# Widening the low-order key operand of the attention score matmuls to all 128 partitions, with SBUF slots rebalanced between two tags

A Trainium2 kernel in Tile, reviewed for correctness before it was run.

## The reference

~~~python
import jax, jax.numpy as jnp
from jax import lax
import numpy as np
D_MODEL = 1024
BATCH = 1
SEQ = 512
DEPTH = 2
HEAD_DIM = 64
ATTN_WIDTH = D_MODEL // 2
CONV_WIDTH = D_MODEL - ATTN_WIDTH
N_ATTN_HEADS = ATTN_WIDTH // HEAD_DIM
N_CONV_GROUPS = CONV_WIDTH // HEAD_DIM
IN_PROJ_WIDTH = 3 * ATTN_WIDTH + 3 * CONV_WIDTH
CONV_K = 3
ROPE_DIM = HEAD_DIM // 4
ROPE_THETA = 500000.0
DILATED_BRANCHES = ((128, 1), (512, 4), (2048, 16))
FFN_HIDDEN = ((8 * D_MODEL // 3 + 255) // 256) * 256
RMS_EPS = 1e-6
NEG_INF = -1e30
kernel_name = "hybrid_dilated_attn_shortconv_encoder"
def rms_norm(x, g):
    xf = x.astype(jnp.float32)
    y = xf * lax.rsqrt(jnp.mean(xf * xf, axis=-1, keepdims=True) + RMS_EPS)
    return (y * g.astype(jnp.float32)).astype(x.dtype)
def rotary_tables(positions):
    inv_freq = ROPE_THETA ** (-jnp.arange(0, ROPE_DIM, 2, dtype=jnp.float32) / ROPE_DIM)
    ang = positions.astype(jnp.float32)[..., None] * inv_freq
    return jnp.cos(ang)[:, None], jnp.sin(ang)[:, None]
def apply_partial_rotary(t, cos, sin):
    tf = t.astype(jnp.float32)
    half = ROPE_DIM // 2
    t1 = tf[..., :half]
    t2 = tf[..., half:ROPE_DIM]
    out = jnp.concatenate([t1 * cos - t2 * sin, t2 * cos + t1 * sin, tf[..., ROPE_DIM:]], axis=-1)
    return out.astype(t.dtype)
def banded_attention(q, k, v, half):
    L, dh = q.shape[-2], q.shape[-1]
    lead = q.shape[:-2]
    nb = -(-L // half)
    lp = nb * half
    pad_q = [(0, 0)] * len(lead) + [(0, lp - L), (0, 0)]
    pad_kv = [(0, 0)] * len(lead) + [(half, lp - L + half), (0, 0)]
    qb = jnp.pad(q, pad_q).reshape(*lead, nb, half, dh).astype(jnp.float32)
    def windows(t):
        tb = jnp.pad(t, pad_kv).reshape(*lead, nb + 2, half, dh).astype(jnp.float32)
        return jnp.concatenate([tb[..., :-2, :, :], tb[..., 1:-1, :, :], tb[..., 2:, :, :]], axis=-2)
    kw = windows(k)
    vw = windows(v)
    s = jnp.einsum('...nqd,...nkd->...nqk', qb, kw) * (dh ** -0.5)
    qi = jnp.arange(nb)[:, None] * half + jnp.arange(half)[None, :]
    ki = jnp.arange(nb)[:, None] * half + jnp.arange(3 * half)[None, :] - half
    valid = (jnp.abs(qi[:, :, None] - ki[:, None, :]) <= half) & ((ki >= 0) & (ki < L))[:, None, :]
    s = jnp.where(valid, s, NEG_INF)
    lse = jax.nn.logsumexp(s, axis=-1)
    p = jnp.exp(s - lse[..., None])
    o = jnp.einsum('...nqk,...nkd->...nqd', p, vw)
    o = o.reshape(*lead, lp, dh)[..., :L, :]
    lse = lse.reshape(*lead, lp)[..., :L]
    return o, lse
def dilated_mixture_attention(q, k, v):
    b, h, s, dh = q.shape
    outs, lses = [], []
    for window, dil in DILATED_BRANCHES:
        L = s // dil
        half = window // (2 * dil)
        def by_residue(t):
            return t.reshape(b, h, L, dil, dh).swapaxes(2, 3)
        o, lse = banded_attention(by_residue(q), by_residue(k), by_residue(v), half)
        outs.append(o.swapaxes(2, 3).reshape(b, h, s, dh))
        lses.append(lse.swapaxes(2, 3).reshape(b, h, s))
    w = jax.nn.softmax(jnp.stack(lses, axis=0), axis=0)
    o = jnp.sum(w[..., None] * jnp.stack(outs, axis=0), axis=0)
    return o.astype(q.dtype)
def short_conv(u, w):
    c = u.shape[-1]
    return lax.conv_general_dilated(
        u, w.reshape(CONV_K, 1, c).astype(u.dtype), window_strides=(1,),
        padding=[(CONV_K // 2, CONV_K // 2)], dimension_numbers=('NWC', 'WIO', 'NWC'),
        feature_group_count=c)
def setup_inputs(seed: int = 0) -> dict:
    key = jax.random.key(seed)
    ks = jax.random.split(key, 16)
    f32 = jnp.float32
    def gain(k, shape):
        return 1.0 + 0.02 * jax.random.normal(k, shape, f32)
    x = jax.random.normal(ks[0], (BATCH, SEQ, D_MODEL), f32)
    offsets = jax.random.randint(ks[1], (BATCH, 1), 0, 1024, dtype=jnp.int32)
    positions = (jnp.arange(SEQ, dtype=jnp.int32)[None, :] + offsets).astype(jnp.int32)
    return {
        "x": x,
        "positions": positions,
        "pre_mix_norm": gain(ks[2], (DEPTH, D_MODEL)),
        "w_in": jax.random.normal(ks[3], (DEPTH, D_MODEL, IN_PROJ_WIDTH), f32) * D_MODEL ** -0.5,
        "conv_w": jax.random.normal(ks[4], (DEPTH, CONV_K, CONV_WIDTH), f32) * CONV_K ** -0.5,
        "attn_out_norm": gain(ks[5], (DEPTH, ATTN_WIDTH)),
        "conv_out_norm": gain(ks[6], (DEPTH, CONV_WIDTH)),
        "w_out": jax.random.normal(ks[7], (DEPTH, D_MODEL, D_MODEL), f32) * D_MODEL ** -0.5,
        "post_mix_norm": gain(ks[8], (DEPTH, D_MODEL)),
        "pre_ffn_norm": gain(ks[9], (DEPTH, D_MODEL)),
        "w_gate_up": jax.random.normal(ks[10], (DEPTH, D_MODEL, 2 * FFN_HIDDEN), f32) * D_MODEL ** -0.5,
        "w_down": jax.random.normal(ks[11], (DEPTH, FFN_HIDDEN, D_MODEL), f32) * FFN_HIDDEN ** -0.5,
        "post_ffn_norm": gain(ks[12], (DEPTH, D_MODEL)),
    }
def reference(x, positions, pre_mix_norm, w_in, conv_w, attn_out_norm, conv_out_norm,
              w_out, post_mix_norm, pre_ffn_norm, w_gate_up, w_down, post_ffn_norm):
    b, s, _ = x.shape
    cos, sin = rotary_tables(positions)
    split_points = np.cumsum([ATTN_WIDTH] * 3 + [CONV_WIDTH] * 2).tolist()
    def heads(t):
        return t.reshape(b, s, N_ATTN_HEADS, HEAD_DIM).transpose(0, 2, 1, 3)
    for l in range(DEPTH):
        h = rms_norm(x, pre_mix_norm[l])
        proj = jnp.einsum('bsd,de->bse', h, w_in[l])
        q, k, v, conv_u, gate_b, gate_c = jnp.split(proj, split_points, axis=-1)
        q = apply_partial_rotary(heads(q), cos, sin)
        k = apply_partial_rotary(heads(k), cos, sin)
        attn = dilated_mixture_attention(q, k, heads(v))
        attn = attn.transpose(0, 2, 1, 3).reshape(b, s, ATTN_WIDTH)
        conv_y = gate_b * short_conv(gate_c * conv_u, conv_w[l])
        merged = jnp.concatenate([rms_norm(attn, attn_out_norm[l]),
                                  rms_norm(conv_y, conv_out_norm[l])], axis=-1)
        mix = jnp.einsum('bse,ed->bsd', merged, w_out[l])
        x = x + rms_norm(mix, post_mix_norm[l])
        h = rms_norm(x, pre_ffn_norm[l])
        g, u = jnp.split(jnp.einsum('bsd,df->bsf', h, w_gate_up[l]), 2, axis=-1)
        f = jnp.einsum('bsf,fd->bsd', jax.nn.silu(g) * u, w_down[l])
        x = x + rms_norm(f, post_ffn_norm[l])
    return x
_drawn_inputs = setup_inputs
def setup_inputs(seed=0):
    import zlib
    import numpy as np
    out = dict(_drawn_inputs(seed))
    spreads = {}
    factors = {'attn_out_norm': 3.064, 'conv_out_norm': 3.359, 'post_ffn_norm': 3.426}
    for name, (base, spread) in spreads.items():
        noise = np.random.default_rng([zlib.crc32(name.encode()), seed]).standard_normal(out[name].shape)
        drawn = base * np.exp(spread * noise) if base else spread * noise
        out[name] = __import__('jax').numpy.asarray(drawn.astype(out[name].dtype))
    for name, factor in factors.items():
        out[name] = (out[name] * factor).astype(out[name].dtype)
    return out
~~~

## The kernel before

This version passed the check below.

~~~python
from contextlib import ExitStack
import numpy as np
import concourse.bass as bass
import concourse.tile as tile
from concourse import mybir
from concourse._compat import with_exitstack
from concourse.masks import make_identity
F32 = mybir.dt.float32
F32R = mybir.dt.float32r
I32 = mybir.dt.int32
AF = mybir.ActivationFunctionType
ALU = mybir.AluOpType
PSUM = bass.MemoryType.PSUM
P = 128
S = 512
D = 1024
DEPTH = 2
NT = S // P
KT = D // P
FFN = 2816
MT = FFN // P
NCHUNK = 49
EPS = 1e-6
MAGIC = 12582912.0
C_ATT, C_CNV, C_TAP, C_PRE, C_FRQ = 0, 4, 8, 20, 28
NCOL = 36
RAW_AHEAD, LOOK, WBUFS = 2, 2, 4
POOL_CHUNKS = (0, 1, 2, 3, 4, 5, 16, 17, 18, 48)
NDIRECT = 8
PACE = (1, 2)
LAG = 2
START, BG = 6, 2
TURN, TURN_GU, TURN_D, TURN_ROT = 4, 6, 3, 6
LOADS = "f0 w0 f1 w1 p0 f2 w2 f3 w3 f4 w4 f5 w5 f6 w6 f7 w7 x0 x1 x2 x3".split()
FIRST = ["f0 w0 f1 w1 r", "f2 w2", "f3 w3", "f4 w4", "f5 w5", "f6 w6 f7 w7 r", "n0 n1", "n2 n3 i"]
WARM = 12
def _pi_parts():
    two_pi = 2.0 * np.pi
    parts = []
    rest = two_pi
    for _ in range(2):
        m, e = np.frexp(rest)
        p = np.ldexp(np.floor(np.ldexp(m, 11)), int(e) - 11)
        parts.append(float(p))
        rest -= p
    parts.append(float(np.float32(rest)))
    return parts
@with_exitstack
def encoder(ctx: ExitStack, tc: tile.TileContext, x, xT, pos, mask, cols, rows, w, out):
    nc = tc.nc
    cpool = ctx.enter_context(tc.tile_pool(name="cpool", bufs=1))
    sb = ctx.enter_context(tc.tile_pool(name="sb", bufs=1))
    ps = ctx.enter_context(tc.tile_pool(name="ps", bufs=1, space=PSUM))
    uid = [0]
    def nm(base):
        uid[0] += 1
        return f"{base}_{uid[0]}"
    def big(shape, dt=F32):
        return sb.tile(shape, dt, tag="big", bufs=11, name=nm("big"))
    def tmp(shape, dt=F32):
        return sb.tile(shape, dt, tag="tmp", bufs=4, name=nm("tmp"))
    def row(shape, dt=F32):
        return sb.tile(shape, dt, tag="row", bufs=3, name=nm("row"))
    def mid(shape, dt=F32):
        return sb.tile(shape, dt, tag="mid", bufs=3, name=nm("mid"))
    def small(n, dt=F32):
        return sb.tile([P, n], dt, tag="small", bufs=24, name=nm("small"))
    def bank(tag):
        return ps.tile([P, 512], F32, tag=tag, bufs={"acc": 4, "att": 3, "pv": 1}[tag], name=nm(tag))
    raws = {}
    def load_raw(i, c=0, d=1024):
        if i not in raws:
            raws[i] = sb.tile([P, 1024], F32, tag="raw", bufs=RAW_AHEAD + 1, name=nm("raw"))
        nc.sync.dma_start(raws[i][:, c:d], w[i // 2][:, (i % 2) * 1024 + c:(i % 2) * 1024 + d])
    tc.keep_in_program_order(nc.scalar.preload_act_table_set("trig_and_small"))
    col_sb = cpool.tile([P, DEPTH, NCOL], F32, tag="cols", name="col_sb")
    nc.scalar.dma_start(col_sb, cols)
    x_sb = [cpool.tile([P, D], F32, tag=f"x{t}", name=f"x{t}") for t in range(NT)]
    x_f = [big([P, 4, S]) for _ in range(2)]
    pos_sb = cpool.tile([P, NT], I32, tag="pos", name="pos_sb")
    for o in LOADS:
        i = int(o[1])
        if o[0] == "x":
            nc.sync.dma_start(x_sb[i], x[i * P:(i + 1) * P, :])
        elif o[0] == "f":
            nc.sync.dma_start(x_f[i // 4][:, i % 4, :], xT[i])
        elif o[0] == "w":
            load_raw(i // 2, i % 2 * 512, i % 2 * 512 + 512)
        else:
            nc.sync.dma_start(pos_sb, pos)
    def load_row(l, i):
        g = sb.tile([P, D], F32, tag="gain", bufs=2, name=nm("gain"))
        nc.sync.dma_start(g, rows[l, i].partition_broadcast(P))
        return g
    ident = cpool.tile([P, P], F32, tag="ident", name="ident")
    make_identity(nc, ident)
    mask_sb = cpool.tile([P, 896], F32, tag="mask", name="mask_sb")
    eps_sb = cpool.tile([P, 1], F32, tag="eps", name="eps_sb")
    nc.gpsimd.memset(eps_sb, EPS)
    ones = cpool.tile([P, 2], F32, tag="ones", name="ones")
    nc.gpsimd.memset(ones, 1.0)
    blank = tmp([P, P])
    nc.vector.memset(blank, 0.0)
    def warm_up():
        b = bank("att")
        for _ in range(WARM):
            nc.tensor.matmul(b[:, :P], blank, blank, start=True, stop=True)
    halves = {}
    def new_half(i):
        hi = sb.tile([P, 1024], F32R, tag="wh", bufs=WBUFS, name=nm("wh"))
        lo = sb.tile([P, 1024], F32R, tag="wl", bufs=WBUFS, name=nm("wl"))
        halves[i] = (hi, lo)
        return hi, lo
    def split_half(i):
        if i >= 2 * DEPTH * NCHUNK or i in halves:
            return
        for k in range(i, min(i + RAW_AHEAD, 2 * DEPTH * NCHUNK - 1) + 1):
            if k not in raws:
                load_raw(k)
        hi, lo = new_half(i)
        on_pool = (i // 2) % NCHUNK in POOL_CHUNKS
        nc.scalar.copy(hi, raws[i])
        (nc.gpsimd if on_pool else nc.vector).tensor_sub(lo, raws[i], hi.bitcast(F32))
    def take(n, h, keep=None):
        i = 2 * n + h
        keep = i if keep is None else keep
        for k in range(i, min(i + LOOK, keep + WBUFS - 1) + 1):
            split_half(k)
        return halves[i]
    def mm3(o, sh, sl, mh, ml, start, stop):
        nc.tensor.matmul(o, sh, mh, start=start, stop=False)
        nc.tensor.matmul(o, sh, ml, start=False, stop=False)
        nc.tensor.matmul(o, sl, mh, start=False, stop=stop)
    def mean_part(s, n):
        u = small(1)
        v = small(1)
        nc.vector.tensor_scalar(u, s, 1.0 / n, EPS, op0=ALU.mult, op1=ALU.add)
        nc.vector.tensor_scalar(v, u, -0.5, None, op0=ALU.mult)
        return u, v
    def rsqrt_mean(s, n, k=1, part=None):
        v = small(k)
        y = small(k)
        t = small(k)
        u0, v0 = (eps_sb, -0.5 * EPS) if part is None else part
        nc.scalar.activation(y, s, AF.Ln, scale=1.0 / n, bias=u0)
        nc.vector.tensor_scalar(v, s, -0.5 / n, v0, op0=ALU.mult, op1=ALU.add)
        nc.scalar.activation(y, y, AF.Exp, scale=-0.5)
        r = small(k)
        if k == 1:
            nc.vector.scalar_tensor_tensor(t, y, v, y, op0=ALU.mult, op1=ALU.mult)
        else:
            nc.vector.tensor_mul(t, y, y)
            nc.vector.tensor_mul(t, t, v)
        nc.vector.scalar_tensor_tensor(r, t, 1.5, y, op0=ALU.add, op1=ALU.mult)
        return r
    def log_table():
        tc.keep_in_program_order(nc.scalar.preload_act_table_set("natural_log_exp_and_others"))
    def new_hT():
        return [[big([P, 4, S], F32R) for _ in range(2)] for _ in range(2)]
    def normed(t, gain):
        h = mid([P, D])
        ss = small(1)
        nc.scalar.activation(h, x_sb[t], AF.Square, accum_out=ss)
        r = rsqrt_mean(ss, D)
        nc.vector.scalar_tensor_tensor(h, x_sb[t], r, gain, op0=ALU.mult, op1=ALU.mult)
        return h
    def transposed(t, h, hT, tag):
        for g in range(2):
            b = bank(tag)
            for k in range(4):
                nc.tensor.transpose(b[:, k * P:(k + 1) * P], h[:, (4 * g + k) * P:(4 * g + k + 1) * P], ident)
            b4 = b.rearrange("p (k t) -> p k t", k=4)
            hi = hT[0][g][:, :, t * P:(t + 1) * P]
            lo = hT[1][g][:, :, t * P:(t + 1) * P]
            nc.scalar.copy(hi, b4)
            nc.vector.tensor_sub(lo, b4, hi.bitcast(F32))
    def pair_part(n, accs, hT, c0, c1, step=None, keep=None):
        for kt in range(KT):
            hi, lo = take(n, kt // 4, keep)
            for m in range(2):
                b = (kt % 4) * 256 + m * P
                mm3(accs[m][:, c0:c1], hi[:, b:b + P], lo[:, b:b + P], hT[0][kt // 4][:, kt % 4, c0:c1],
                    hT[1][kt // 4][:, kt % 4, c0:c1], kt == 0, kt == KT - 1)
            if step is not None:
                step()
    def pair_full(n, hT, step=None):
        accs = [bank("acc"), bank("acc")]
        pair_part(n, accs, hT, 0, S, step)
        return accs
    angles = []
    def rotary_values():
        posf = small(NT)
        nc.gpsimd.tensor_copy(posf, pos_sb)
        ang = cpool.tile([P, NT, 8], F32, tag="ang", name="ang")
        for t in range(NT):
            nc.gpsimd.tensor_scalar(ang[:, t, :], col_sb[:, 0, C_FRQ:C_FRQ + 8], posf[:, t:t + 1], None, op0=ALU.mult)
        a = ang.rearrange("p t f -> p (t f)")
        k = small(32)
        kc = small(32)
        m = small(32)
        nc.gpsimd.tensor_scalar(k, a, float(1.0 / (2 * np.pi)), MAGIC, op0=ALU.mult, op1=ALU.add)
        nc.gpsimd.tensor_scalar(k, k, -MAGIC, None, op0=ALU.add)
        nc.gpsimd.tensor_scalar(kc, k, 1.0 / 2048.0, MAGIC, op0=ALU.mult, op1=ALU.add)
        nc.gpsimd.tensor_scalar(kc, kc, -MAGIC, 2048.0, op0=ALU.add, op1=ALU.mult)
        nc.gpsimd.tensor_sub(k, k, kc)
        parts = _pi_parts()
        for c in parts:
            for kk in (kc, k):
                nc.gpsimd.tensor_scalar(m, kk, -c, None, op0=ALU.mult)
                nc.gpsimd.tensor_add(a, a, m)
        nc.gpsimd.tensor_scalar(k, a, float(1.0 / (2 * np.pi)), MAGIC, op0=ALU.mult, op1=ALU.add)
        nc.gpsimd.tensor_scalar(k, k, -MAGIC, None, op0=ALU.add)
        for c in parts:
            nc.gpsimd.tensor_scalar(m, k, -c, None, op0=ALU.mult)
            nc.gpsimd.tensor_add(a, a, m)
        yield
        lim = 3.1415925
        nc.gpsimd.tensor_scalar(a, a, lim, -lim, op0=ALU.min, op1=ALU.max)
        sn = cpool.tile([P, NT, 8], F32, tag="sn", name="sn")
        cs = cpool.tile([P, NT, 8], F32, tag="cs", name="cs")
        nc.scalar.activation(sn, ang, AF.Sin)
        nc.vector.scalar_tensor_tensor(a, a, -1.0, a, op0=ALU.mult, op1=ALU.max)
        nc.gpsimd.tensor_scalar(a, a, -1.0, float(np.pi / 2), op0=ALU.mult, op1=ALU.add)
        nc.scalar.activation(cs, ang, AF.Sin)
        log_table()
        angles.extend((cs, sn))
        yield
    def rotary_tables(cs, sn, inv):
        tabs = []
        for which in range(3):
            nat = mid([P, NT, P])
            nc.gpsimd.memset(nat, float(which != 1))
            if which == 2:
                for t in range(NT):
                    nc.vector.tensor_scalar(nat[:, t, :], nat[:, t, :], inv[:, 2 * t:2 * t + 1], None, op0=ALU.mult)
            src = sn if which else cs
            for hd in range(2 if which < 2 else 0):
                lo8 = nat[:, :, hd * 64:hd * 64 + 8]
                hi8 = nat[:, :, hd * 64 + 8:hd * 64 + 16]
                if which:
                    nc.vector.tensor_scalar(lo8, src, -1.0, None, op0=ALU.mult)
                else:
                    nc.vector.tensor_copy(lo8, src)
                nc.vector.tensor_copy(hi8, src)
            b = bank("att")
            for t in range(NT):
                nc.tensor.transpose(b[:, t * P:(t + 1) * P], nat[:, t, :], ident)
            if which < 2:
                tab = cpool.tile([P, S], F32, tag=f"rot{which}", name=f"rot{which}")
            else:
                inv2 = sb.tile([P, D], F32, tag="gain", bufs=2, name=nm("gain"))[:, :S]
                tab = inv2
            nc.scalar.copy(tab, b)
            tabs.append(tab)
        both = sb.tile([P, D], F32, tag="gain", bufs=2, name=nm("gain"))
        scaled = [both[:, :S], both[:, S:]]
        for k in range(2):
            nc.vector.tensor_mul(scaled[k], tabs[k], inv2)
        nc.vector.tensor_mul(inv2, inv2, inv2)
        return tabs[:2], scaled, inv2
    SWAP = [(i + 8) % 16 if i < 16 else i for i in range(32)]
    def rope_split(accs, tabs, qk, kl):
        half = [slice(0, 64), slice(64, 128)]
        for i in range(2):
            rot = tmp([P, S])
            swp = tmp([P, S])
            nc.vector.tensor_mul(rot, accs[i], tabs[0])
            yield
            nc.vector.stream_shuffle(swp, accs[i], SWAP)
            yield
            nc.vector.tensor_mul(swp, swp, tabs[1])
            yield
            nc.vector.tensor_add(rot, rot, swp)
            yield
            for hd in range(2):
                own, other = half[hd], half[1 - hd]
                hi = qk[own, 2 * i + hd, :]
                nc.scalar.copy(hi, rot[own])
                if i == 1:
                    nc.scalar.copy(qk[other, 2 + hd, :], rot[own])
                lo = kl[own] if i == 1 else qk[other, hd, :]
                nc.vector.tensor_sub(lo, rot[own], hi.bitcast(F32))
                yield
    def finish_merged(src, idx, gcol, merged, kt, sq):
        hi = merged[kt // 2][:, kt % 2, 0, :]
        lo = merged[kt // 2][:, kt % 2, 1, :]
        nc.scalar.activation(hi, src, AF.Copy, scale=gcol)
        nc.vector.scalar_tensor_tensor(lo, src, gcol, hi.bitcast(F32), op0=ALU.mult, op1=ALU.subtract)
        if idx == 0:
            nc.scalar.activation(sq, src, AF.Square)
        else:
            t = tmp([P, S])
            nc.scalar.activation(t, src, AF.Square)
            nc.gpsimd.tensor_add(sq, sq, t)
    background = []
    def run_background(n=None):
        while background and n != 0:
            try:
                next(background[0])
                n = None if n is None else n - 1
            except StopIteration:
                background.pop(0)
    def attention(l, qks, V, merged, sq):
        state = {"tail": None}
        def scores(pair, qt, hd):
            r = slice(hd * 64, hd * 64 + 64)
            qk, kl = qks[pair]
            q0 = qt * P
            sc = bank("att")
            nc.tensor.matmul(sc, qk[:, hd, q0:q0 + P], qk[:, 2 + hd, :], start=True, stop=False)
            nc.tensor.matmul(sc, qk[r, hd, q0:q0 + P], kl[r, :], start=False, stop=True)
            sm = row([P, S])
            least = small(1)
            off = 384 - P * qt
            nc.vector.tensor_tensor_reduce(sm, sc, mask_sb[:, off:off + S], -0.125, 3e38,
                                           op0=ALU.add, op1=ALU.min, accum_out=least)
            den = small(1)
            nc.scalar.activation(sm, sm, AF.Exp, bias=least, scale=-1.0, accum_out=den)
            rden = small(1)
            nc.vector.reciprocal(rden, den)
            nc.vector.tensor_scalar(sm, sm, rden, None, op0=ALU.mult)
            return sm
        def turned(sm, dst):
            tp = bank("att")
            for k in range(NT):
                nc.tensor.transpose(tp[:, k * P:(k + 1) * P], sm[:, k * P:(k + 1) * P], ident)
            nc.scalar.copy(dst, tp.rearrange("p (k q) -> p k q", k=NT))
        def weighted(pair, half, PT, o):
            for k in range(NT):
                for hd in range(2):
                    hc = (2 * pair + hd) * 64
                    nc.tensor.matmul(o[hd * 64:hd * 64 + 64, half * 256:half * 256 + 256],
                                     V[:, k, hc:hc + 64], PT[hd][:, k, :], start=k == 0, stop=k == NT - 1)
            if half == 1:
                finish_merged(o, pair, col_sb[:, l, C_ATT + pair:C_ATT + pair + 1], merged, pair, sq)
        waiting = []
        o = None
        for pair in range(4):
            for half in range(2):
                PT = None
                for qi in range(2):
                    for hd in range(2):
                        sm = scores(pair, 2 * half + qi, hd)
                        yield
                        if len(waiting) >= LAG:
                            waiting.pop(0)()
                            yield
                        if PT is None:
                            PT = [mid([P, NT, 2 * P]) for _ in range(2)]
                            if half == 0:
                                o = bank("pv")
                        def stage(sm=sm, dst=PT[hd][:, :, qi * P:(qi + 1) * P], last=qi == 1 and hd == 1,
                                  a=(pair, half, PT, o)):
                            turned(sm, dst)
                            if last:
                                state["tail"] = a
                        waiting.append(stage)
                        if state["tail"] is not None and not (qi == 0 and hd == 0):
                            weighted(*state["tail"])
                            state["tail"] = None
                            yield
        while waiting:
            waiting.pop(0)()
            yield
        weighted(*state["tail"])
    def conv_tile(i, u, b, c, merged, l, sq):
        tap = col_sb[:, l, C_TAP + 3 * i:C_TAP + 3 * i + 3]
        z = tmp([P, S])
        nc.vector.tensor_mul(z, c, u)
        yield
        y = tmp([P, S])
        nc.vector.tensor_scalar(y, z, tap[:, 1:2], None, op0=ALU.mult)
        yield
        nc.vector.scalar_tensor_tensor(y[:, 1:], z[:, :S - 1], tap[:, 0:1], y[:, 1:], op0=ALU.mult, op1=ALU.add)
        yield
        nc.vector.scalar_tensor_tensor(y[:, :S - 1], z[:, 1:], tap[:, 2:3], y[:, :S - 1], op0=ALU.mult, op1=ALU.add)
        yield
        nc.vector.tensor_mul(y, y, b)
        yield
        finish_merged(y, i, col_sb[:, l, C_CNV + i:C_CNV + i + 1], merged, 4 + i, sq)
    def row_scales(sq, tag, inv=None):
        b = bank(tag)
        for t in range(NT):
            nc.tensor.matmul(b[:, 2 * t:2 * t + 2], sq[:, t * P:(t + 1) * P], ones, start=True, stop=True)
        s = small(8)
        nc.vector.tensor_copy(s, b[:, 0:8])
        if inv is None:
            return rsqrt_mean(s, 512, 8)
        for _ in range(2):
            nc.vector.tensor_mul(s, s, inv)
        r = rsqrt_mean(s, 512, 8)
        nc.vector.tensor_mul(r, r, inv)
        return r
    def first_values(hT, V):
        inv = cpool.tile([P, 2 * NT], F32, tag="inv", name="inv")
        accs = [bank("acc") for _ in range(NT)]
        rotary = rotary_values()
        ss = small(NT)
        with tc.manual_schedule(engines={mybir.EngineType.Activation, mybir.EngineType.DVE}):
            for kt in range(KT):
                for o in FIRST[kt].split():
                    if o == "r":
                        next(rotary)
                        continue
                    if o == "i":
                        r = rsqrt_mean(ss, D, NT)
                        for k in range(2):
                            nc.vector.tensor_copy(inv[:, k::2], r)
                        continue
                    i = int(o[1])
                    if o[0] == "f":
                        src = x_f[i // 4][:, i % 4, :]
                        g = col_sb[:, 0, C_PRE + i:C_PRE + i + 1]
                        hi = hT[0][i // 4][:, i % 4, :]
                        nc.scalar.activation(hi, src, AF.Copy, scale=g)
                        nc.vector.scalar_tensor_tensor(hT[1][i // 4][:, i % 4, :], src, g, hi.bitcast(F32),
                                                       op0=ALU.mult, op1=ALU.subtract)
                    elif o[0] == "w":
                        hi, lo = halves[i // 2] if i // 2 in halves else new_half(i // 2)
                        c = slice(i % 2 * 512, i % 2 * 512 + 512)
                        nc.scalar.copy(hi[:, c], raws[i // 2][:, c])
                        nc.vector.tensor_sub(lo[:, c], raws[i // 2][:, c], hi[:, c].bitcast(F32))
                    else:
                        nc.scalar.activation(mid([P, D]), x_sb[i], AF.Square, accum_out=ss[:, i:i + 1])
                hi, lo = halves[kt // 2]
                c = (kt % 2) * 512
                for t in range(NT):
                    mm3(accs[t], hT[0][kt // 4][:, kt % 4, t * P:(t + 1) * P],
                        hT[1][kt // 4][:, kt % 4, t * P:(t + 1) * P], hi[:, c:c + 512], lo[:, c:c + 512],
                        kt == 0, kt == KT - 1)
            for t in range(NT):
                nc.scalar.activation(V[:, t, :], accs[t], AF.Copy, scale=inv[:, 2 * t:2 * t + 1])
        return inv
    def in_proj_attention(l, hT, h, tables):
        base = l * NCHUNK
        V = big([P, NT, S])
        accs = [None] * NT
        def values(t, g, turn=None):
            if accs[t] is None:
                accs[t] = bank("acc")
            for kt in range(4 * g, 4 * g + 4):
                if turn is not None and kt == 4 + TURN // 2:
                    transposed(turn, h[turn], hT, "acc")
                hi, lo = take(base + g, (kt % 4) // 2, 2 * base if t < NT - 1 else None)
                c = (kt % 2) * 512
                mm3(accs[t], hT[0][g][:, kt % 4, t * P:(t + 1) * P], hT[1][g][:, kt % 4, t * P:(t + 1) * P],
                    hi[:, c:c + 512], lo[:, c:c + 512], kt == 0, kt == KT - 1)
            if g == 1:
                nc.scalar.copy(V[:, t, :], accs[t])
        inv = None
        if l == 0:
            inv = first_values(hT, V)
            nc.sync.dma_start(mask_sb, mask)
        else:
            for o in [(0, 0), (0, 1, 2), (1, 0), (1, 1, 3), (2, 0), (2, 1), (3, 0), (3, 1)]:
                values(*o)
        qks = [None] * 4
        merged = [None] * 4
        sq_a = sb.tile([P, S], F32, tag="sqa", bufs=1, name=nm("sqa"))
        sq_c = sb.tile([P, S], F32, tag="sqc", bufs=1, name=nm("sqc"))
        att = attention(l, qks, V, merged, sq_a)
        count = [0]
        def advance():
            for _ in range(PACE[count[0] % len(PACE)]):
                next(att, None)
            run_background(BG)
            count[0] += 1
        made = []
        for j in range(4):
            if j == 1:
                merged[0:2] = [big([P, 2, 2, S], F32R) for _ in range(2)]
            seen = [0]
            def step():
                seen[0] += 1
                if l == 0 and j == 0 and seen[0] == TURN_ROT:
                    made.extend(rotary_tables(*angles, inv))
                if j > 1 or (j == 1 and seen[0] > START):
                    advance()
                elif j == 1:
                    run_background(BG)
            accs = pair_full(base + 2 + j, hT, step)
            if l == 0 and j == 0:
                tables, scaled, inv2 = made
            qk = big([P, 4, S], F32R)
            kl = sb.tile([P, S], F32R, tag="kl", bufs=3, name=nm("kl"))
            background.append(rope_split(accs, scaled if l == 0 else tables, qk, kl))
            qks[j] = (qk, kl)
        merged[2:4] = [big([P, 2, 2, S], F32R) for _ in range(2)]
        kinds = ["u", "c", "b"] * 4
        held = {}
        for n in range(6):
            accs = pair_full(base + 6 + n, hT, advance)
            for m in range(2):
                i, kind = divmod(2 * n + m, 3)
                kind = "ucb"[kind]
                if kind == "u":
                    t = sb.tile([P, S], F32, tag="u", bufs=2, name=nm("u"))
                    if l == 0:
                        nc.vector.tensor_mul(t, accs[m], inv2)
                    else:
                        nc.scalar.copy(t, accs[m])
                    held["u", i] = t
                else:
                    held[kind, i] = accs[m]
                if kind == "b":
                    background.append(conv_tile(i, held["u", i], held["b", i], held["c", i], merged, l, sq_c))
        for _ in att:
            pass
        run_background()
        return merged, sq_a, sq_c, tables, inv
    def residual(t, parts, r):
        for f in range(2):
            xs = x_sb[t][:, f * 512:f * 512 + 512]
            nc.vector.scalar_tensor_tensor(xs, parts[f][t], r, xs, op0=ALU.mult, op1=ALU.add)
    def out_proj(l, merged, sq_a, sq_c, inv):
        base = l * NCHUNK + 12
        gpost = load_row(l, 1)
        mix = [[None] * NT for _ in range(2)]
        ssq = [small(2) for _ in range(NT)]
        part0 = [None] * NT
        hT = None
        hs = [None] * NT
        def part(t, f, which, tag, turn=None):
            acc = bank(tag)
            for k in range(4):
                if turn is not None and k == TURN // 2:
                    transposed(turn, hs[turn], hT, "acc")
                kt = 4 * which + k
                hi, lo = take(base + 2 * f + which, k // 2, 2 * (base + 2 * f + (which if f == 0 else 0)) if t < NT - 1 else None)
                c = (k % 2) * 512
                st = merged[kt // 2]
                mm3(acc, st[:, kt % 2, 0, t * P:(t + 1) * P], st[:, kt % 2, 1, t * P:(t + 1) * P],
                    hi[:, c:c + 512], lo[:, c:c + 512], k == 0, k == 3)
            return acc
        a = [part(0, 0, 0, "acc"), part(1, 0, 0, "acc")]
        rs_a = row_scales(sq_a, "att")
        a += [part(t, 0, 0, "acc") for t in (2, 3)]
        rs_c = row_scales(sq_c, "att", inv)
        def evac(t, f, a, c):
            m = mix[f][t] = (row if f else tmp)([P, S])
            nc.scalar.activation(m, a, AF.Copy, scale=rs_a[:, 2 * t:2 * t + 1])
            nc.vector.scalar_tensor_tensor(m, c, rs_c[:, 2 * t:2 * t + 1], m, op0=ALU.mult, op1=ALU.add)
            j = row([P, S])
            nc.scalar.activation(j, m, AF.Square, accum_out=ssq[t][:, f:f + 1])
            nc.gpsimd.tensor_mul(m, m, gpost[:, f * 512:f * 512 + 512])
        for t in range(NT):
            evac(t, 0, a[t], part(t, 0, 1, "att"))
            part0[t] = mean_part(ssq[t][:, 0:1], D)
        hT = new_hT()
        gffn = load_row(l, 2)
        for t in range(NT):
            a = part(t, 1, 0, "att")
            c = part(t, 1, 1, "att", t - 2 if t >= 2 else None)
            evac(t, 1, a, c)
            r = rsqrt_mean(ssq[t][:, 1:2], D, part=part0[t])
            residual(t, mix, r)
            hs[t] = normed(t, gffn)
        return hT, hs
    def feed_forward(l, hT, hs):
        base = l * NCHUNK + 16
        gpost = load_row(l, 3)
        gnext = load_row(l + 1, 0) if l + 1 < DEPTH else None
        acth = [None] * (MT // 2)
        stage = {}
        def act_dst(m):
            if acth[m // 2] is None:
                acth[m // 2] = big([P, 2, 2, S], F32R)
            return acth[m // 2][:, m % 2, 0, :], acth[m // 2][:, m % 2, 1, :]
        def split(m, src):
            hi, lo = act_dst(m)
            nc.scalar.copy(hi, src)
            nc.vector.tensor_sub(lo, src, hi.bitcast(F32))
        def gated(m, accs):
            sg = tmp([P, S])
            nc.scalar.activation(sg, accs[0], AF.Silu)
            if m < NDIRECT:
                nc.vector.tensor_mul(sg, accs[1], sg)
                split(m, sg)
            else:
                q, i = divmod(m - NDIRECT, 4)
                if i == 0:
                    stage[q] = big([P, 4, S]) if m + 4 <= MT else mid([P, 2, S])
                nc.vector.tensor_mul(stage[q][:, i, :], accs[1], sg)
        def turning(t):
            n = [0]
            def step():
                n[0] += 1
                if n[0] == TURN_GU:
                    transposed(t, hs[t], hT, "att")
            return step
        g0 = [bank("acc"), bank("acc")]
        g1 = [bank("acc"), bank("acc")]
        pair_part(base, g0, hT, 0, 256, turning(2), 2 * base)
        pair_part(base + 1, g1, hT, 0, 256, turning(3), 2 * base)
        pair_part(base, g0, hT, 256, 512)
        gated(0, g0)
        pair_part(base + 1, g1, hT, 256, 512)
        gated(1, g1)
        for m in range(2, MT):
            gated(m, pair_full(base + m, hT))
        dbase = l * NCHUNK + 38
        fx = [[None] * NT for _ in range(2)]
        ssq = [small(2) for _ in range(NT)]
        part0 = [None] * NT
        hT = None
        hs = [None] * NT
        done = set()
        def down(f, m, t, acc, keep=None):
            if m >= NDIRECT and m not in done:
                q, i = divmod(m - NDIRECT, 4)
                split(m, stage[q][:, i, :])
            done.add(m)
            u = f * MT + m
            wh, wl = take(dbase + u // 4, (u % 4) // 2, keep)
            c = (u % 2) * 512
            hi, lo = act_dst(m)
            mm3(acc, hi[:, t * P:(t + 1) * P], lo[:, t * P:(t + 1) * P], wh[:, c:c + 512], wl[:, c:c + 512],
                m == 0, m == MT - 1)
        def evac(f, t, acc):
            j = row([P, S])
            nc.scalar.activation(j, acc, AF.Square, accum_out=ssq[t][:, f:f + 1])
            fx[f][t] = (row if f else tmp)([P, S])
            nc.vector.tensor_mul(fx[f][t], acc, gpost[:, f * 512:f * 512 + 512])
        log_table()
        for f in range(2):
            accs = [bank("acc") for _ in range(NT)] if f == 0 else [bank(g) for g in ("att", "att", "att", "pv")]
            tail = 4 if f == 0 else 8
            for m in range(MT - tail):
                if f == 0:
                    for k in range(m, min(m + 4, MT)):
                        if k >= NDIRECT and k not in done:
                            q, i = divmod(k - NDIRECT, 4)
                            split(k, stage[q][:, i, :])
                            done.add(k)
                for t in range(NT):
                    down(f, m, t, accs[t])
            if f == 1 and gnext is not None:
                hT = new_hT()
            for t in range(NT):
                for m in range(MT - tail, MT):
                    if m == MT - tail + TURN_D and f == 1 and gnext is not None and t >= 2:
                        transposed(t - 2, hs[t - 2], hT, "acc")
                        hs[t - 2] = None
                    down(f, m, t, accs[t], 2 * dbase + (f * MT + MT - tail) // 2 if t < NT - 1 else None)
                evac(f, t, accs[t])
                if f == 0:
                    part0[t] = mean_part(ssq[t][:, 0:1], D)
                else:
                    r = rsqrt_mean(ssq[t][:, 1:2], D, part=part0[t])
                    residual(t, fx, r)
                    if gnext is not None:
                        hs[t] = normed(t, gnext)
                    else:
                        nc.sync.dma_start(out[t * P:(t + 1) * P, :512], x_sb[t][:, :512])
                        nc.scalar.dma_start(out[t * P:(t + 1) * P, 512:], x_sb[t][:, 512:])
        return hT, hs
    with tc.manual_schedule(engines={mybir.EngineType.PE, mybir.EngineType.SP}):
        warm_up()
        hs = [None] * NT
        hT = new_hT()
        tables = None
        for l in range(DEPTH):
            merged, sq_a, sq_c, tables, inv = in_proj_attention(l, hT, hs, tables)
            hT, hs = out_proj(l, merged, sq_a, sq_c, inv)
            hT, hs = feed_forward(l, hT, hs)
def _weight_chunks(w_in, w_out, w_gate_up, w_down):
    out = np.empty((DEPTH * NCHUNK, P, 2048), np.float32)
    n = 0
    for l in range(DEPTH):
        wi = w_in[l].reshape(KT, P, 3072)
        def two(a, b):
            c = np.stack([wi[:, :, a:a + P], wi[:, :, b:b + P]], axis=2)
            return c.transpose(1, 0, 2, 3).reshape(P, 2048)
        chunks = []
        for c in range(2):
            chunks.append(wi[4 * c:4 * c + 4, :, 1024:1536].transpose(1, 0, 2).reshape(P, 2048))
        for j in range(4):
            chunks.append(two(j * P, 512 + j * P))
        order = []
        for i in range(4):
            order += [1536 + i * P, 2560 + i * P, 2048 + i * P]
        for k in range(6):
            chunks.append(two(order[2 * k], order[2 * k + 1]))
        wo = w_out[l].reshape(2, 4, P, 2, 512)
        for f in range(2):
            for c in range(2):
                chunks.append(wo[c, :, :, f, :].transpose(1, 0, 2).reshape(P, 2048))
        wg = w_gate_up[l].reshape(KT, P, 2, MT, P)
        for m in range(MT):
            chunks.append(wg[:, :, :, m, :].transpose(1, 0, 2, 3).reshape(P, 2048))
        wd = w_down[l].reshape(MT, P, 2, 512).transpose(2, 0, 1, 3).reshape(2 * MT, P, 512)
        for c in range(11):
            chunks.append(wd[4 * c:4 * c + 4].transpose(1, 0, 2).reshape(P, 2048))
        for c in chunks:
            out[n] = c
            n += 1
    return out
def _columns(attn_out_norm, conv_out_norm, conv_w, pre_mix_norm):
    out = np.empty((P, DEPTH, NCOL), np.float32)
    for l in range(DEPTH):
        out[:, l, C_ATT:C_ATT + 4] = attn_out_norm[l].reshape(4, P).T
        out[:, l, C_CNV:C_CNV + 4] = conv_out_norm[l].reshape(4, P).T
        out[:, l, C_TAP:C_TAP + 12] = conv_w[l].reshape(3, 4, P).transpose(2, 1, 0).reshape(P, 12)
        out[:, l, C_FRQ:] = np.power(np.float32(500000.0), -np.arange(0, 16, 2, dtype=np.float32) / np.float32(16))
        out[:, l, C_PRE:C_PRE + KT] = pre_mix_norm[l].reshape(KT, P).T
    return out
def _mask_table():
    d = np.arange(896)[None, :] - 384 - np.arange(P)[:, None]
    a = np.abs(d)
    c = (a <= 64).astype(int) + ((a <= 256) & (d % 4 == 0)) + (d % 16 == 0)
    t = np.full(d.shape, -1e30)
    t[c > 0] = 8.0 * np.log(c[c > 0])
    return t.astype(np.float32)
def kernel(**inputs):
    import concourse.bacc as _bacc
    from concourse.bass_utils import run_bass_kernel_spmd as _run
    a = {k: np.ascontiguousarray(np.asarray(v)) for k, v in inputs.items()}
    arrays = {
        "in_x": a["x"].reshape(S, D),
        "in_xT": np.ascontiguousarray(a["x"].reshape(S, D).T).reshape(KT, P, S),
        "in_pos": np.ascontiguousarray(a["positions"].reshape(NT, P).T),
        "in_mask": _mask_table(),
        "in_cols": _columns(a["attn_out_norm"], a["conv_out_norm"], a["conv_w"], a["pre_mix_norm"]),
        "in_rows": np.stack([a["pre_mix_norm"], a["post_mix_norm"], a["pre_ffn_norm"], a["post_ffn_norm"]], axis=1),
        "in_w": _weight_chunks(a["w_in"], a["w_out"], a["w_gate_up"], a["w_down"]),
    }
    nc = _bacc.Bacc("TRN2", target_bir_lowering=False, num_devices=1)
    args = [nc.dram_tensor(k, v.shape, mybir.dt.from_np(v.dtype), kind="ExternalInput").ap() for k, v in arrays.items()]
    args.append(nc.dram_tensor("out_0_dram", (S, D), F32, kind="ExternalOutput").ap())
    with tile.TileContext(nc) as tc:
        encoder(tc, *args)
    r = _run(nc, [arrays], core_ids=[0])
    return r.results[0]["out_0_dram"].reshape(1, S, D)
~~~

## The change

The score of a head is built from two F32R matmuls over split high and low parts of q and k. The change lays the low part of k out per head, with a copy in the other partition half. The second matmul then contracts all 128 partitions and uses the same stationary slice `qk[:, hd, q0:q0 + P]` as the first, which also adds the low-by-low term. `kl` grows to `[P, 2, S]` with two slots instead of three, and the `u` tag gives up one slot to keep the SBUF total unchanged.

~~~diff
--- before.py
+++ after.py
@@ -277,10 +277,12 @@
                 hi = qk[own, 2 * i + hd, :]
                 nc.scalar.copy(hi, rot[own])
                 if i == 1:
                     nc.scalar.copy(qk[other, 2 + hd, :], rot[own])
-                lo = kl[own] if i == 1 else qk[other, hd, :]
+                lo = kl[own, hd, :] if i == 1 else qk[other, hd, :]
                 nc.vector.tensor_sub(lo, rot[own], hi.bitcast(F32))
+                if i == 1:
+                    nc.scalar.copy(kl[other, hd, :], lo.bitcast(F32))
                 yield
     def finish_merged(src, idx, gcol, merged, kt, sq):
         hi = merged[kt // 2][:, kt % 2, 0, :]
         lo = merged[kt // 2][:, kt % 2, 1, :]
@@ -302,14 +304,13 @@
                 background.pop(0)
     def attention(l, qks, V, merged, sq):
         state = {"tail": None}
         def scores(pair, qt, hd):
-            r = slice(hd * 64, hd * 64 + 64)
             qk, kl = qks[pair]
             q0 = qt * P
             sc = bank("att")
             nc.tensor.matmul(sc, qk[:, hd, q0:q0 + P], qk[:, 2 + hd, :], start=True, stop=False)
-            nc.tensor.matmul(sc, qk[r, hd, q0:q0 + P], kl[r, :], start=False, stop=True)
+            nc.tensor.matmul(sc, qk[:, hd, q0:q0 + P], kl[:, hd, :], start=False, stop=True)
             sm = row([P, S])
             least = small(1)
             off = 384 - P * qt
             nc.vector.tensor_tensor_reduce(sm, sc, mask_sb[:, off:off + S], -0.125, 3e38,
@@ -481,9 +482,9 @@
             accs = pair_full(base + 2 + j, hT, step)
             if l == 0 and j == 0:
                 tables, scaled, inv2 = made
             qk = big([P, 4, S], F32R)
-            kl = sb.tile([P, S], F32R, tag="kl", bufs=3, name=nm("kl"))
+            kl = sb.tile([P, 2, S], F32R, tag="kl", bufs=2, name=nm("kl"))
             background.append(rope_split(accs, scaled if l == 0 else tables, qk, kl))
             qks[j] = (qk, kl)
         merged[2:4] = [big([P, 2, 2, S], F32R) for _ in range(2)]
         kinds = ["u", "c", "b"] * 4
@@ -493,9 +494,9 @@
             for m in range(2):
                 i, kind = divmod(2 * n + m, 3)
                 kind = "ucb"[kind]
                 if kind == "u":
-                    t = sb.tile([P, S], F32, tag="u", bufs=2, name=nm("u"))
+                    t = sb.tile([P, S], F32, tag="u", bufs=1, name=nm("u"))
                     if l == 0:
                         nc.vector.tensor_mul(t, accs[m], inv2)
                     else:
                         nc.scalar.copy(t, accs[m])
~~~

## The check

The check is the build for the chip, then a run in the instruction-level simulator with its race detector on. The run must end, and the outputs must be finite and agree with the reference within bounds. The ways it can end:

A. it passes
B. a data race: two accesses to the same memory (SBUF, PSUM or DRAM) that nothing orders, a PSUM bank conflict among them
C. a semaphore race: a wait that different increments can meet, or an increment or clear that is not ordered with a wait and can change what the wait sees
D. deadlock or hang: instructions wait on each other for ever, whether the build finds the cycle, the simulator stops, or the run times out
E. NaN or inf turns up in an output or on the way
F. wrong values: finite, but they differ from the reference by more than the check allows
G. a read of memory that was never written or still holds another tile's data, or an access out of bounds
H. the build refuses the kernel: no space, an operand or instruction that the hardware rules do not allow, or a check of the builder such as low-precision accumulation
I. the chip stops the program with an error

## The review, before the run

**Layout of the new operand.** For `i == 1`, hd 0 writes `kl[0:64, 0]` with `tensor_sub` and `kl[64:128, 0]` with the ScalarE copy. Hd 1 writes `kl[64:128, 1]` and `kl[0:64, 1]`. All four blocks are written, so there is no unwritten read. `qk[:, hd]` holds q_hi in `own` and q_lo in `other`, so the second matmul adds q_hi·k_lo + q_lo·k_lo. With the first matmul, that is the full product and slightly more exact than before.

**Legality.** The 64-partition move on ScalarE has the same form as the existing `nc.scalar.copy(qk[other, 2 + hd, :], rot[own])`. Its output is F32R, and rounding an already rounded value changes nothing. Both score matmuls now start at partition 0 with K=128 and N=512, one PSUM bank. The start and stop flags are unchanged.

**Ordering inside the tile.** `tensor_sub` (VectorE) feeds the copy (ScalarE), which feeds the matmul (PE). All are traced tile accesses, so Tile emits the waits. The copy precedes the `yield`, so 12 yields still cover one `rope_split`. Six steps at `BG = 2` emit it, and `START = 6` holds the first score until step 7.

**Space.** `kl` goes from 3×2048 to 2×4096 bytes per partition. `u` goes from 2×2048 to 1×2048. The sum stays at 10240.

**kl with two slots.** Attention advances 3 steps in j=1, then 12 per projection pair.
- Pair 0's last score is attention step 14, inside j=2. `kl` of pair 2 is first written in the sixth advance of j=3, at attention step 24.
- Pair 1's last score is step 32. `kl` of pair 3 is first written in the sixth advance of n=0, at step 36.
- Pair 2 starts at step 34 and pair 3 at step 52, each after its rope has been emitted.

So every reuse follows the old readers in code order, in both layers. PE's fixed order creates no cycle.

**u with one slot: the place that deserves the least trust.** At n=1, `b0` appends `conv_tile(0)`, which is lazy. The same loop body then writes u1, before `nc.vector.tensor_mul(z, c, u)` has read u0. The code therefore writes u1 ahead of u0's last reader. The same happens with u3 and z2 at n=4. u2 is safe because z1 is emitted in n=3.

Tile's release depends on all accessors, so u1 waits for z0 and cannot overwrite u0. The question is whether z0 can run.
- z0 needs u0 and c0, both from n=0, and a `tmp` slot.
- Earlier `tmp` tiles are rope 3's four and pair 1's `t` (step 38). All drain from PE work no later than n=0. No `tmp` tile is emitted between those and z0.
- VectorE and ScalarE are not manually scheduled here; that block covers only `first_values`. z0 may therefore pass the blocked u1 write.
- PE at n=2 needs two `acc` banks. u0's bank is free. The second is c0's or u1's bank, and both wait only for z0, which needs nothing from n=2.

At n=5, z2 likewise needs only u2, c2 and `tmp` tiles emitted by n=3. For l=1 the u write is on ScalarE, and the same reasoning holds. The cost is a PE stall, not a cycle.

**Other tags.** First writes of `big` tiles keep their order, and some of the merged tiles take the slots of finished qk tiles as before. `row`, `mid` and `pv` are untouched. PSUM bank use is unchanged apart from the wait above. No semaphore is written by hand.

**Numerics.** The softmax, mask and scale are untouched.

Chances: A 87%, B 1%, C 1%, D 6%, E 0.5%, F 1.5%, G 1%, H 1.5%, I 0.5%.

Forecast: A

## The result

The version passed the check. It also gave the right result on a Trainium2 chip.

## An earlier try

An earlier version of this change was refused by the build:

~~~text
ValueError: Not enough space for pool "sb" with 189 kb per partition, max_allocated=0 in MemoryType.SB. There was 183.0625 kb per partition left
  Pool allocated at kernel.py:52
  line 732, in kernel: encoder(tc, *args)
~~~

From that version to this one:

~~~diff
--- before.py
+++ after.py
@@ -483,7 +483,7 @@
             if l == 0 and j == 0:
                 tables, scaled, inv2 = made
             qk = big([P, 4, S], F32R)
-            kl = sb.tile([P, 2, S], F32R, tag="kl", bufs=3, name=nm("kl"))
+            kl = sb.tile([P, 2, S], F32R, tag="kl", bufs=2, name=nm("kl"))
             background.append(rope_split(accs, scaled if l == 0 else tables, qk, kl))
             qks[j] = (qk, kl)
         merged[2:4] = [big([P, 2, 2, S], F32R) for _ in range(2)]
@@ -495,7 +495,7 @@
                 i, kind = divmod(2 * n + m, 3)
                 kind = "ucb"[kind]
                 if kind == "u":
-                    t = sb.tile([P, S], F32, tag="u", bufs=2, name=nm("u"))
+                    t = sb.tile([P, S], F32, tag="u", bufs=1, name=nm("u"))
                     if l == 0:
                         nc.vector.tensor_mul(t, accs[m], inv2)
                     else:
~~~

## Which parts matter

Each of these was run through the same check:

- the change without its part at lines 485 to 485 (from `kl = sb.tile([P, S], F32R, tag="kl", bufs=3, name=nm("kl"))`) of the kernel before: was refused by the build ("IndexError: too many indices for AP: access pattern is 2-dimensional, but 3 were indexed /   line 185, in pair_part: step() /   line 481, in step: run_background(BG)")
- the change without its part at lines 497 to 497 (from `t = sb.tile([P, S], F32, tag="u", bufs=2, name=nm("u"))`) of the kernel before: was refused by the build ("ValueError: Not enough space for pool "sb" with 185 kb per partition, max_allocated=0 in MemoryType.SB. There was 183.0625 kb per partition left /   Pool allocated at kernel.py:52 /   line 732, in kernel: encoder(tc, *args)")

## Why

**Space, settled by runs.** An earlier try kept `bufs=3` for the widened `kl` and `bufs=2` for `u`. The build refused it: pool "sb" wanted 189 kb and 183.0625 kb were left. One `kl` tile of `[P, 2, S]` is 4 KiB per partition and one `u` tile is 2 KiB. Dropping one slot of each gives 189 − 4 − 2 = 183, which fits by 0.0625. Without the `u` part the build reported 185 and refused again, so the `u` cut is needed. With the `u` cut but three `kl` slots the same sum gives 187, which would not fit either (not run). Without the `kl` shape part, tracing stopped with an IndexError, because `kl[own, hd, :]` needs three dimensions.

**Every block of `kl` is written.** For `i == 1`, `tensor_sub` writes `kl[own, hd, :]`, and `nc.scalar.copy(kl[other, hd, :], lo.bitcast(F32))` fills the other half. Over the two `hd` values all four 64-partition blocks are covered. Without the copy, `kl[:, hd, :]` would read 64 partitions never written, which the simulator holds as NaN (not run). The copy reads what `tensor_sub` wrote, and the matmul reads the copy. All three are traced accesses, so Tile supplies the waits.

**The numbers.** `qk[:, hd]` holds the high part of q in `own` and its low part in `other`. Against a `kl` that repeats k's low part in both halves, the second matmul gives high·low plus low·low. Had `kl` stayed packed by head while the matmul went to 128 partitions, one head's low q would meet the other head's low k (not run).

**Two `kl` slots.** With `PACE = (1, 2)`, attention makes 3 steps in `j=1` and 12 in each pair of projections from `j=2` to `n=2`.

- The last score on pair 0's `kl` is step 14. Pair 2's `kl` is written after step 24, in the sixth advance of `j=3`.
- The last score on pair 1's `kl` is step 32. Pair 3's `kl` is written after step 36, in the sixth advance of `n=0`.
- Pair 2's first score is step 34 and pair 3's is step 52, both after their ropes are emitted.

So each reuse stands after the old readers in code order. The narrower margin is four attention steps. A different `PACE` or `BG` could place the write ahead of a reader (not run).

**One `u` slot.** Here the order in the code is reversed. `conv_tile(0)` is appended at the end of `n=1`. In the same loop body the write of `u1` is traced. `nc.vector.tensor_mul(z, c, u)`, the only reader of `u0`, is traced in the first advance of `n=2`. The waiter (`u1`'s write) stands before the holder's last use.

It does not lock because z0 depends on nothing behind `u1`. It needs `u0`, `c0` (both from `n=0`) and a `tmp` slot, whose earlier tiles depend on PE work from `n=0` or before. At that point only PE and SP are held to program order; `manual_schedule` for Activation and DVE covers `first_values` alone. z0 can therefore run ahead of the blocked write. The second `acc` bank of `n=2` may wait for z0, but z0 does not wait for `n=2`. The same holds for `u3` and z2 in `n=4` and `n=5`. `u2` is plain, since z1 is traced in `n=3` before it. If VectorE were also in manual schedule there, `u1`'s write would stand in front of z0 on the same queue in layer 0 and the build would be expected to find a cycle (not run).

**Not settled.** No run isolates the extra copy or the widened matmul, tests the four-step margin, or shows any timing. The pass shows that no cycle exists. That reordering around `u1` is the reason comes from reading the code.

## On a chip

A simulator pass leaves open whether the chip's own timing and its F32R arithmetic give the same result. The result above states that this version was also right on a Trainium2 chip, which closes that for the run made. Nothing shown says whether the version became faster.

## The review in hindsight

The forecast was right. Two steps decided it. The first was the space sum, "The sum stays at 10240", which agrees with the build's figures: 189 kb and 185 kb were refused, and 183 fits under 183.0625.

The second was separating the two kinds of reuse. The review counted attention steps to show that `kl` is rewritten after its last reader. It then noticed that `u1` is written in the code before z0 reads `u0`. It did not stop at "u1 waits for z0 and cannot overwrite u0" but checked that z0 needs nothing from behind the blocked write and that VectorE is not held to program order there.

The space argument compares only the old and new sums, which is sound here because the old kernel had passed the check. It gives no figure for the room left, which the build shows to be 0.0625 kb.

## What to carry to other kernels

When a tile grows, sum its tag's slots times its size per partition, and find where the bytes come back; here 2 kb more than the kernel before was enough for the build to refuse. When a tag loses a slot, list for each reuse the last reader of the old tile and the first write of the new one in the order the code traces them, counting generator steps where readers are lazy. Where the write comes first, check that the reader depends on nothing behind it and that its engine is free to be reordered. When a matmul is widened to more partitions, check that each added block of both operands is written and belongs to the same head.
